# A change to a kernel

A Trainium2 kernel in raw Bass. Each change is traced through the code before it is run; then its result is given, and at the end why.

## The inputs

From the reference program:

~~~python
D_MODEL = 1024
BATCH = 1
SEQ = 128
DEPTH = 2
DEC_BATCH = 1
DEC_SEQ = 128
PAST_LEN = 128
GRID_W = 64
BLOCK = 128
WINDOW = 128
ROPE_BASE = 10000.0
A_HEADS = 8
A_KV_HEADS = 2
A_GROUP = A_HEADS // A_KV_HEADS
A_HEAD_DIM = 64
A_SCALE = A_HEAD_DIM ** -0.5
MLA_HEADS = 8
MLA_Q_RANK = 256
MLA_KV_RANK = 128
MLA_NOPE_DIM = 64
MLA_ROPE_DIM = 32
MLA_V_DIM = 64
MLA_SCALE = (MLA_NOPE_DIM + MLA_ROPE_DIM) ** -0.5
A_Q_W = A_HEADS * A_HEAD_DIM
A_KV_W = A_KV_HEADS * A_HEAD_DIM
AB_SPLITS = (A_Q_W, A_Q_W + A_KV_W, A_Q_W + 2 * A_KV_W,
             A_Q_W + 2 * A_KV_W + MLA_Q_RANK,
             A_Q_W + 2 * A_KV_W + MLA_Q_RANK + MLA_KV_RANK)
AB_IN_W = A_Q_W + 2 * A_KV_W + MLA_Q_RANK + MLA_KV_RANK + MLA_ROPE_DIM
AB_OUT_W = A_Q_W + MLA_HEADS * MLA_V_DIM
S5_WIDTH = D_MODEL
S5_GROUP_CH = 16
S5_GROUPS = S5_WIDTH // S5_GROUP_CH
S5_STATE = 64
N_EXPERTS = 64
TOP_K = 6
EXPERT_FF = 128
SHARED_FF = 128
ROUTED_SCALE = 2.5
N_EVEN = (DEPTH + 1) // 2
LN_EPS = 1e-5
~~~

The reference program's inputs, by name, type and shape:

~~~text
x_prompt: float32 [1, 128, 1024]
x_sample: float32 [1, 128, 1024]
c: float32 [1, 1024]
cache_attn_k: float32 [1, 1, 128, 2, 64]
cache_attn_v: float32 [1, 1, 128, 2, 64]
cache_mla_ckv: float32 [1, 1, 128, 128]
cache_mla_krope: float32 [1, 1, 128, 32]
state_ssm: float32 [1, 1, 2, 2, 64, 64]
c_ctx: float32 [1024]
ada_w: float32 [2, 1024, 6144]
ada_b: float32 [2, 6144]
ln_mix_g: float32 [2, 1024]
ln_mix_b: float32 [2, 1024]
ln_ffn_g: float32 [2, 1024]
ln_ffn_b: float32 [2, 1024]
w_in_ab: float32 [1, 1024, 1184]
attn_sink: float32 [1, 8]
mla_q_norm: float32 [1, 256]
mla_kv_norm: float32 [1, 128]
mla_w_uq: float32 [1, 256, 768]
mla_w_ukv: float32 [1, 128, 1024]
w_out_ab: float32 [1, 1024, 1024]
w_in_c: float32 [1, 1024, 1024]
s5_lam_re: float32 [1, 2, 64, 64]
s5_lam_im: float32 [1, 2, 64, 64]
s5_log_dt: float32 [1, 2, 64]
s5_b_re: float32 [1, 2, 64, 64, 16]
s5_b_im: float32 [1, 2, 64, 64, 16]
s5_c_re: float32 [1, 2, 64, 16, 64]
s5_c_im: float32 [1, 2, 64, 16, 64]
s5_d: float32 [1, 1024]
w_out_c: float32 [1, 1024, 2048]
router_w: float32 [2, 1024, 64]
router_bias: float32 [2, 64]
exp_w_gate: float32 [2, 64, 1024, 128]
exp_w_up: float32 [2, 64, 1024, 128]
exp_w_down: float32 [2, 64, 128, 1024]
sh_w_gate: float32 [2, 1024, 128]
sh_w_up: float32 [2, 1024, 128]
sh_w_down: float32 [2, 128, 1024]
~~~

## The kernel

This version passes the check below. Parts that the changes do not touch are left out, as marked.

~~~python
import math
from contextlib import ExitStack
import numpy as np
import concourse.bass as bass
from concourse import mybir
F32 = mybir.dt.float32
F32R = mybir.dt.float32r
U32 = mybir.dt.uint32
ALU = mybir.AluOpType
ACT = mybir.ActivationFunctionType
AX_X = mybir.AxisListType.X
P = 128
D = 1024
KD = D // P
TOK = 128
REQ = 2
# ... lines 17 to 29 left out
NE, TOPK, FF = 64, 6, 128
# ... lines 31 to 33 left out
RING = 4
SLOT = 3 * KD * FF
# ... lines 36 to 41 left out
RJ = REQ * NC5
NAT = G5 // 4
# ... lines 44 to 112 left out
R_TRI = 0
# ... lines 114 to 122 left out
def build(nc, t, outs):
# ... lines 124 to 126 left out
    with top:
        def sb(name, shape, dt=F32, scope=top):
            return scope.enter_context(nc.sbuf_tensor(name, shape, dt))
        layer_sems = []
        def sem(name):
            layer_sems.append(nc.alloc_semaphore(name=name))
            return layer_sems[-1]
        def lasting_sem(name):
            return nc.alloc_semaphore(name=name)
# ... lines 136 to 142 left out
        raw = [sb(f"raw{i}", [P, SLOT]) for i in range(RING)]
# ... lines 144 to 179 left out
        def part_slice(sp, w, k, slot, landed):
            l, part = PARTS[w]
            view = t["ada_w"][l].rearrange("(p k) n -> p k n", k=KD)
            sp.dma_start(slot, view[:, k, part * D:(part + 1) * D]).then_inc(landed, 16)
        def part_bias(sp, w, bias, landed):
            l, part = PARTS[w]
            for r in range(REQ):
                sp.dma_start(bias[r:P:32, :], t["ada_b"][l, part * D:(part + 1) * D].rearrange("(q n) -> q n", q=4)).then_inc(landed, 16)
        def part_product(pe, bank, k, slot, col=0, first=0, last=KD - 1):
# ... lines 189 to 201 left out
        def part_gate(sp, w, landed, tile=None):
# ... lines 203 to 205 left out
        class Modulate:
            def __init__(self, name, s, scope, columns_ready=None, channel=lambda k: slice(k, D, KD), hl=None):
# ... lines 208 to 214 left out
                self.lo = sem(name + "_low")
# ... lines 216 to 232 left out
            def vector(self, dve, between=None):
# ... lines 234 to 243 left out
                for r in range(REQ):
                    dve.wait_ge(self.hi[r], 1)
                    at = slice(r * TOK, (r + 1) * TOK)
                    dve.tensor_tensor(self.l[:, :, at], self.HT[:, :, at], self.h[:, :, at].bitcast(F32), ALU.subtract).then_inc(self.lo, 1)
# ... lines 248 to 251 left out
        class Norm:
# ... lines 253 to 267 left out
            def sync(self, sp):
                sp.dma_start(self.gb[:, 0, :], self.g_ap.partition_broadcast(P)).then_inc(self.landed, 16)
                sp.dma_start(self.gb[:, 1, :], self.b_ap.partition_broadcast(P)).then_inc(self.landed, 16)
            def vector(self, dve):
# ... lines 272 to 277 left out
                def summed(r):
                    dve_step(dve, dve.scalar_tensor_tensor(self.tmp[:, r, :], X[:, r, :], ALPHA, self.tmp[:, r, :], ALU.mult, ALU.add,
                                                           accum_out=self.st[:, r, 0:1]))
                    dve.tensor_scalar(self.st[:, r, 1:2], self.st[:, r, 0:1], 1.0 / D, None, ALU.mult).then_inc(self.mean, 1)
                    dve.tensor_scalar(self.st[:, r, 2:3], self.st[:, r, 0:1], -1.0 / D, None, ALU.mult).then_inc(self.mean, 1)
# ... lines 283 to 285 left out
                def scaled(r):
                    dve_step(dve, dve.scalar_tensor_tensor(X[:, r, :], self.tmp[:, r, :], self.st[:, r, 1:2], self.gb[:, 0, :],
                                                           ALU.subtract, ALU.mult))
                    rstd(r)
                    dve.scalar_tensor_tensor(X[:, r, :], X[:, r, :], self.rs[:, r, 1:2], self.gb[:, 1, :], ALU.mult, ALU.add).then_inc(self.done[r], 1)
# ... lines 291 to 301 left out
            def scalar(self, act):
                act.wait_ge(s_eps, 1)
                act_step(act, act.activation(self.rs[:, 0, 3:4], eps[:, 0:1], ACT.Sqrt))
                for r in range(REQ):
                    act.wait_ge(self.mean, 2 * r + 2)
                    act.activation(PS[:, self.banks[2 * r]:self.banks[2 * r] + 2, :].rearrange("p b n -> p (b n)"), self.tmp[:, r, :], ACT.Square,
                                   bias=self.st[:, r, 2:3], accum_out=self.mv[:, r, 0:1]).then_inc(self.var, 1)
                    act.wait_ge(self.var, r + 1)
                    act.activation(self.rs[:, r, 0:1], self.mv[:, r, 0:1], ACT.Sqrt, bias=eps[:, 0:1], scale=1.0 / D).then_inc(self.std, 1)
        class Project:
            def __init__(self, name, w, width, count, bank, lh, ll, scope, evac):
# ... lines 313 to 316 left out
                self.landed = [sem(f"{name}_landed{i}") for i in range(RING)]
                self.hi, self.lo = sem(name + "_high"), sem(name + "_low")
                self.mm = sem(name + "_multiplied")
                self.ready = [sem(f"{name}_out{r}") for r in range(REQ)]
            def raw(self, b):
                return raw[b % RING][:, 0:KD * self.width].rearrange("p (k n) -> p k n", k=KD)
            def load(self, sp, b):
                sp.dma_start(self.raw(b), self.view[:, :, b * self.width:(b + 1) * self.width]).then_inc(self.landed[b % RING], 16)
            act_between = dve_between = pe_before = lambda self, eng, b: None
            fresh = None
# ... lines 327 to 336 stand in the diff
                if b == 0 and self.half_hi:
                    act.activation(self.wh[0][:, 0:KD // 2, :], self.raw(0)[:, 0:KD // 2, :], ACT.Copy).then_inc(self.half_hi, 1)
                    act.activation(self.wh[0][:, KD // 2:, :], self.raw(0)[:, KD // 2:, :], ACT.Copy).then_inc(self.hi, 1)
                    return
                act.activation(self.wh[b % 2][:, :, :], self.raw(b), ACT.Copy).then_inc(self.hi, 1)
            def low(self, dve, b):
                if b == 0 and self.half_hi:
                    dve.wait_ge(self.half_hi, 1)
                    dve.tensor_tensor(self.wl[0][:, 0:KD // 2, :], self.raw(0)[:, 0:KD // 2, :], self.wh[0][:, 0:KD // 2, :].bitcast(F32),
                                      ALU.subtract).then_inc(self.half_lo, 1)
                    dve.wait_ge(self.hi, 1)
                    dve.tensor_tensor(self.wl[0][:, KD // 2:, :], self.raw(0)[:, KD // 2:, :], self.wh[0][:, KD // 2:, :].bitcast(F32),
                                      ALU.subtract).then_inc(self.lo, 1)
                    return
                dve.wait_ge(self.hi, b + 1)
                dve.tensor_tensor(self.wl[b % 2][:, :, :], self.raw(b), self.wh[b % 2][:, :, :].bitcast(F32),
                                  ALU.subtract).then_inc(self.lo, 1)
# ... lines 354 to 369 left out
            def tensor(self, pe):
                for b in range(self.count):
# ... lines 372 to 374 left out
                    else:
                        pe.wait_ge(self.lo, b + 1)
                    for r in range(REQ):
                        out = self.bank(b, r)
                        if b == 0 and self.fresh:
                            at = slice(r * TOK, r * TOK + TOK)
                            pe.wait_ge(self.fresh.hi[r], 1)
                            for k in range(KD):
                                if r == 0 and k == KD // 2:
                                    pe.wait_ge(self.lo, 1)
                                pe.matmul(out, self.lh[:, k, at], self.wh[0][:, k, :], start=(k == 0), stop=False, skip_group_check=True)
                                pe.matmul(out, self.lh[:, k, at], self.wl[0][:, k, :], start=False, stop=False, skip_group_check=True)
                            pe.wait_ge(self.fresh.lo, r + 1)
# ... lines 388 to 398 left out
        class Turn:
            def __init__(self, name, src, oh, ol):
                self.src, self.oh, self.ol = src, oh, ol
                self.turned, self.hi, self.lo = sem(name + "_turned"), sem(name + "_high"), sem(name + "_low")
# ... lines 403 to 414 left out
            def vector(self, dve):
                for q in range(4):
                    dve.wait_ge(self.hi, q + 1)
                    at = (slice(None), slice(q % 2 * 4, q % 2 * 4 + 4), slice(q // 2 * TOK, q // 2 * TOK + TOK))
                    dve.tensor_tensor(self.ol[at], PS[:, q, :].rearrange("p (k t) -> p k t", k=4), self.oh[at].bitcast(F32),
                                      ALU.subtract).then_inc(self.lo, 1)
# ... lines 421 to 516 left out
        class S5Tables:
# ... lines 518 to 538 left out
            def load(self, sp):
                sp.dma_start(self.par[:, :, :], t["s5_par"]).then_inc(self.landed, 16)
                sp.dma_start(self.x0[:, :, :, :].rearrange("p a i q -> p (a i q)"), t["s5_x0"]).then_inc(self.landed, 16)
            def store(self, sp):
# ... lines 543 to 546 left out
                sp.dma_start(sc_d, self.sc[:, :]).then_inc(s5_spilled, 16)
# ... lines 548 to 573 left out
            def vector(self, dve):
                S, CX, R = self.S, self.CX, self.R
# ... lines 576 to 628 left out
            def more(self, dve):
                CX = self.CX
# ... lines 631 to 645 left out
            def tables(self, act):
                CX, pk, sc = self.CX, self.pk, self.sc
# ... lines 648 to 668 left out
            def gpsimd(self, pool):
                CX = self.CX
# ... lines 671 to 697 left out
        def mixer0(project_in, project_out_holder):
            proj, merged = project_in.proj, project_in.merged
            ring, ring_landed = project_in.ring, project_in.ring_landed
            ckv, kcv, krc, norms, sink = project_in.ckv, project_in.kcv, project_in.krc, project_in.norms, project_in.sink
            landed = project_in.inputs_landed
            with ExitStack() as scope:
# ... lines 704 to 714 left out
                w_landed, w_used = [sem(f"mix0_slice_landed{j}") for j in range(RING)], sem("mix0_slices_used")
# ... lines 716 to 718 left out
                def mix0_slice(sp, k):
                    sp.dma_start(raw[k % RING][:, 0:2 * D], w_view[:, k, 0:2 * D]).then_inc(w_landed[k % RING], 16)
                with nc.Block() as block:
                    @block.sync
                    def _(sp):
# ... lines 724 to 733 left out
                        for k in range(RING, KD):
                            sp.wait_ge(w_used, k - RING + 1)
                            mix0_slice(sp, k)
                            if k == RING:
                                sp.wait_ge(b_zero, 2)
                                for r in range(REQ):
                                    sp.dma_start(bias0[r:P:32, :], t["ada_b"][0, 0:2 * D].rearrange("(q n) -> q n", q=4)).then_inc(b_landed, 16)
                        for j in range(RING):
                            sp.wait_ge(w_used, RING + j + 1)
# ... lines 743 to 753 left out
                        sp.wait_ge(pr.p.lo, 1)
                        sp.dma_start(raw[0][:, 0:2 * H * QK].rearrange("p (k n) -> p k n", k=2),
                                     t["mla_w_uq"][0].rearrange("(p k) n -> p k n", k=2)).then_inc(pr.uq_landed, 16)
                        sp.dma_start(raw[0][:, 2 * H * QK:2 * H * QK + H * (NOPE + VD)], t["mla_w_ukv"][0]).then_inc(pr.uq_landed, 16)
                        s5.store(sp)
                    @block.tensor
                    def _(pe):
                        pe.wait_ge(cond_ready, 1)
                        for k in range(KD):
                            pe.wait_ge(w_landed[k % RING], 16 * (k // RING + 1))
# ... lines 764 to 811 left out
            with ExitStack() as scope:
# ... lines 813 to 844 left out
                def part(pe, w, bank):
                    for k in range(KD):
                        pe.wait_ge(ring_landed[k], 16 * (w + 1))
                        part_product(pe, bank, k, ring[k]).then_inc(r_used, 1)
# ... lines 849 to 917 left out
                with nc.Block() as block:
# ... lines 919 to 1004 left out
                    def _(pe):
# ... lines 1006 to 1038 left out
                        for i in range(6):
# ... lines 1040 to 1043 left out
                            pe.matmul(PS[:, bank, :], ckvT[:, i // 2, :], raw[0][:, w0:w0 + 512], start=True, stop=True).then_inc(kv_mm, 1)
# ... lines 1045 to 1079 left out
        class EarlyParts:
# ... lines 1081 to 1087 left out
            def load(self, sp):
                for k in range(SIDE):
                    part_slice(sp, 4, k, self.more[k], self.landed)
                sp.dma_start(self.pick[:, :], t["pick"][:, 0:P]).then_inc(self.bias_landed, 16)
                for n in range(2):
                    l, part = PARTS[4 + n]
                    sp.dma_start(self.bias[0:4, n, :], t["ada_b"][l, part * D:(part + 1) * D].rearrange("(q n) -> q n", q=4)).then_inc(self.bias_landed, 16)
                    sp.dma_start(self.bias[4:8, n, :], t["pick"][4:8, P:P + 256]).then_inc(self.bias_landed, 16)
                for k in range(SIDE):
                    sp.wait_ge(part_used, SIDE * 3 + k + 1)
                    part_slice(sp, 5, k, self.in0.ring[k], part_landed[k])
# ... lines 1099 to 1105 left out
            def first(self, pe):
                for k in range(KD):
                    pe.wait_ge(part_landed[k], 16 * 4)
                    part_product(pe, 7, k, self.in0.ring[k]).then_inc(part_used, 1)
            def rest(self, pe):
                pe.wait_ge(self.bias_landed, 16 * 5)
                for n in range(2):
# ... lines 1113 to 1115 left out
                    for k in range(KD):
                        if n:
                            pe.wait_ge(part_landed[k], 16 * 5)
                        part_product(pe, n, k, (self.in0.ring if n else self.more)[k], last=KD).then_inc(part_used, 1)
# ... lines 1120 to 1133 left out
        def run_layer0():
            first_own = len(layer_sems)
            with ExitStack() as outer:
# ... lines 1137 to 1146 left out
                w_out = LateProject("w_out_ab", t["w_out_ab"][0], 256, 4,
                                    lambda b, r: PS[:, 4 + 2 * r + b // 2, b % 2 * 256:b % 2 * 256 + 256], None, None, None)
                mixer0(in0, w_out)
                with ExitStack() as scope:
# ... lines 1151 to 1157 left out
                    w_out.pe_before = lambda pe, b: pe.wait_ge(part_ready, 4) if b == 2 else None
                    norm = Norm("ln_mix0", 0, 0, [4, 5, 6, 7], lambda e, r: e.wait_ge(w_out.mm, 8), scope, t["ln_mix_g"][0:1, :], t["ln_mix_b"][0:1, :],
                                tmp=in0.merged)
                    with nc.Block() as block:
                        @block.sync
                        def _(sp):
                            parts.load(sp)
                            norm.sync(sp)
                            for j in range(RING):
                                sp.wait_ge(w_out.lo, j + 1)
# ... lines 1168 to 1170 left out
                        def _(pe):
                            turn.tensor(pe)
                            parts.first(pe)
                            pe.wait_ge(turn.lo, 4)
# ... lines 1175 to 1190 left out
        class LateProject(Project):
            def __init__(self, name, w, width, count, bank, lh, ll, evac, landed=None):
                self.name, self.width, self.count, self.bank, self.lh, self.ll, self.evac = name, width, count, bank, lh, ll, evac
                self.view = w.rearrange("(p k) n -> p k n", k=KD)
                self.landed = landed or [sem(f"{name}_landed{i}") for i in range(RING)]
                self.hi, self.lo = sem(name + "_high"), sem(name + "_low")
# ... lines 1197 to 1202 left out
        class SideParts:
# ... lines 1204 to 1207 left out
            def load(self, eng, m):
                part_slice(eng, W_SIDE + m // SIDE, m % SIDE, self.ring[:, m % RING, :], part_landed[m % RING])
# ... lines 1210 to 1251 left out
            def tensor(self, pe, i):
# ... lines 1253 to 1255 left out
                for m in (2 * i, 2 * i + 1):
                    n, y = divmod(m, SIDE)
                    pe.wait_ge(part_landed[y % RING], 16 * SIDE // RING * n + 16 * (RING_PARTS + y // RING + 1))
                    part_product(pe, 2, y, self.ring[:, y % RING, :], 256, 2 * i % SIDE, 2 * i % SIDE + 1).then_inc(part_used, 1)
# ... lines 1260 to 1441 left out
        class Channels:
# ... lines 1443 to 1446 left out
            def tensor(self, pe):
                for r in range(REQ):
                    for half in range(2):
                        for i in range(4):
                            k = half * 4 + i
                            mm = pe.transpose(PS[:, 2 * r + half, i * P:(i + 1) * P], X[:, r, k:D:KD], ident)
# ... lines 1453 to 1467 left out
        class SparseMoe:
            BASE = NE // 4
            SPREAD = [4, 9, 0, 6, 10, 2, 7, 11, 1, 5, 8, 3]
            ORDER = [0, 1, 2, 3] + [g for n, x in enumerate(SPREAD) for g in (NE // 4 + x, 4 + n)]
            STEPS = NT // 4
            def __init__(self, l):
                self.l = l
                self.up_landed = [sem(f"moe{l}_up_landed{i}") for i in range(3)]
                self.down_landed = [sem(f"moe{l}_down_landed{i}") for i in range(3)]
                self.extra_up_landed = [sem(f"moe{l}_extra_up_landed{i}") for i in range(2)]
                self.extra_down_landed = [sem(f"moe{l}_extra_down_landed{i}") for i in range(2)]
            def expert(self, e):
                return t["exp_gate_up"][self.l, e], t["exp_w_down"][self.l, e]
            def load_up(self, sp, tile, source, landed):
# ... lines 1482 to 1487 stand in the diff
                self.load_down(sp, raw[j], down, self.down_landed[0])
            def extra(self, i):
                return self.ORDER[i] >= self.BASE
            def earlier(self, i):
                return sum(1 for x in range(i) if self.extra(x) == self.extra(i))
            def run(self, prefetch, final):
                l, order, steps = self.l, self.ORDER, self.STEPS
# ... lines 1495 to 1501 stand in the diff
                    if l:
                        shared_at, side, s5 = 10, None, None
                        HT = columns(ring[11][:, 0:2 * D])
                        xg = [columns(G[:, i, :, :].rearrange("p r d -> p (r d)")) for i in range(2)]
                    else:
                        shared_at, side = 7, SideParts(scope)
                        spare = sb(n + "columns", [P, 2 * D], F32, scope)
# ... lines 1509 to 1511 left out
                    shared = ring[shared_at]
                    mod = Channels(n + "mod", 2, HT, (ffn1_columns if l else ffn0_columns, 64))
                    xh = sb(n + "x_high", [P, REQ, KD, P], F32R, scope)
                    xl = sb(n + "x_low", [P, REQ, KD, P], F32R, scope)
# ... lines 1516 to 1522 stand in the diff
                    early = xg[0][:, :, :].rearrange("p k t -> p (k t)")
                    two = lambda ap: ap.rearrange("p (r e) -> p r e", r=REQ)
                    rw = early[:, 0:512].rearrange("p (k e) -> p k e", k=KD)
                    rb = early[:, 512:512 + NE]
                    sel, away = two(early[:, 640:768]), two(early[:, 768:896])
                    sc, mask, gt = two(sg[:, :]), two(hid[:, :]), two(hT[:, :])
# ... lines 1529 to 1541 left out
                    names = ("route_landed", "router_landed", "shared_up_landed", "shared_down_landed", "scored", "scores", "turned_back", "x_back",
                             "x_low", "shared_up", "shared_act", "shared_hid", "shared_down", "masked", "placed", "places", "places_turned", "placesT",
                             "slots", "gates", "gates_turned", "gatesT", "counts", "offsets", "extras", "extra_mm", "extra_ready",
                             "gathered", "xg_act", "xg_dve", "slots_turned", "slotsT", "up", "silu", "hidden", "hid_turned", "hidT",
                             "y", "y_high", "y_low", "combined", "first_request_done", "gate_column")
                    s = {k: sem(n + k) for k in names}
                    rows_of = lambda ap: ap[:, 0:2 * D].rearrange("p (r d) -> p r d", r=REQ)
                    rest = (ring[4], ring[5], ring[6]) if l else (spare, xg[0][:, :, :].rearrange("p k t -> p (k t)"), ring[4])
                    gate_rows_of = rows_of(rest[2]) if l else xh[:, :, :, :].bitcast(F32).rearrange("p r k t -> p r (k t)")
                    norm = Norm(f"ln_ffn{l}", l, 1, [4, 5, 6, 7],
                                lambda e, r: e.wait_ge(*((s["combined"], steps) if r else (s["first_request_done"], 1))), scope,
                                t["ln_ffn_g"][l:l + 1, :], t["ln_ffn_b"][l:l + 1, :],
                                tmp=rows_of(rest[0]), gb=rows_of(rest[1]), gate=gate_rows_of, small=route[:, R_TRI:R_TRI + 36])
                    ups = lambda i, q: tile(i, q)[:, 0:2 * D].rearrange("p (a k f) -> p k a f", a=2, k=KD)
# ... lines 1556 to 1558 left out
                    with nc.Block() as block:
                        @block.sync
                        def _(sp):
                            sp.dma_start(rw, t["router_w"][l].rearrange("(p k) e -> p k e", k=KD)).then_inc(s["router_landed"], 16)
                            sp.dma_start(rb, t["router_bias"][l:l + 1, :].partition_broadcast(P)).then_inc(s["router_landed"], 16)
                            for a, k in enumerate(("sh_w_gate", "sh_w_up")):
                                sp.dma_start(shared[:, a * D:(a + 1) * D], t[k][l].rearrange("(p k) f -> p (k f)", k=KD)).then_inc(s["shared_up_landed"], 16)
                            sp.dma_start(route[:, :], t["route"]).then_inc(s["route_landed"], 16)
                            self.load_down(sp, shared, t["sh_w_down"][l], s["shared_down_landed"])
                            if side:
                                side.first(sp)
                                s5.first(sp)
                            for i in range(1, steps):
                                if self.extra(i):
# ... lines 1573 to 1584 stand in the diff
                            sp.wait_ge(s["y"], 2 * (steps - 2))
                            if l:
                                part_gate(sp, 9, gate_landed[1][1], norm.gate)
                            norm.sync(sp)
                            if side:
                                s5.into_stored(sp)
                            if prefetch:
                                sp.wait_ge(s["y"], 2 * steps - 2)
                                for j in range(RING):
# ... lines 1594 to 1603 left out
                        def _(pool):
# ... lines 1605 to 1612 left out
                            def rows(i, q, at, table, landed):
                                j = 4 * (order[i] - self.BASE) + q
                                pool.indirect_dma_start(tile(i, q)[:, at], None, table, bass.IndirectOffsetOnAxis(ap=rows_at[:, j:j + 1], axis=0),
                                                        bounds_check=DEPTH * NE * P - 1, oob_is_err=False).then_inc(landed[self.earlier(i) % 2], 16)
                            for i in range(steps):
                                if not self.extra(i):
                                    continue
                                pool.wait_ge(s["up"], i - before + 1)
                                for q in range(4):
                                    rows(i, q, slice(0, 2 * D), pair_rows, self.extra_up_landed)
# ... lines 1623 to 1626 left out
                        def _(act):
# ... lines 1628 to 1630 left out
                            act.activation(sc, PS[:, 0, 0:REQ * NE].rearrange("p (r e) -> p r e", r=REQ), ACT.Sigmoid).then_inc(s["scores"], 1)
# ... lines 1632 to 1650 left out
                            for i in range(steps):
# ... lines 1652 to 1654 left out
                                act.wait_ge(s["up"], i + 1)
# ... lines 1656 to 1668 left out
                                for h in range(2):
                                    act.wait_ge(s["y"], 2 * i + h + 1)
                                    copy(Yh[:, h * 512:h * 512 + 512], PS[:, h, :]).then_inc(s["y_high"], 1)
# ... lines 1672 to 1677 left out
                        def _(dve):
# ... lines 1679 to 1734 left out
                            for i in range(steps):
# ... lines 1736 to 1758 left out
                                for h in range(2):
                                    dve.wait_ge(s["y_high"], 2 * i + h + 1)
                                    at = slice(h * 512, h * 512 + 512)
                                    tt(Yl[:, at], PS[:, h, :], Yh[:, at].bitcast(F32), ALU.subtract).then_inc(s["y_low"], 1)
# ... lines 1763 to 1773 left out
                        def _(pe):
# ... lines 1775 to 1834 left out
                            def combine(i):
                                pe.wait_ge(s["y_low"], 2 * i + 2)
# ... lines 1837 to 1846 left out
                            for i in range(steps):
# ... lines 1848 to 1864 left out
                                seen = self.earlier(i)
                                if self.extra(i):
                                    pe.wait_ge(self.extra_up_landed[seen % 2], 64 * (seen // 2 + 1))
                                else:
                                    pe.wait_ge(self.up_landed[seen % 3], 64 * (seen // 3 + 1))
# ... lines 1870 to 1874 left out
                                mm.then_inc(s["up"], 1)
# ... lines 1876 to 1890 left out
                                if p < last_pair:
                                    pe.wait_ge(s["slots"], 2 * p + 4)
                                    wait(pe, s["y_low"], 2 * i)
# ... lines 1894 to 1913 left out
                                if self.extra(i):
                                    pe.wait_ge(self.extra_down_landed[seen % 2], 64 * (seen // 2 + 1))
                                else:
                                    pe.wait_ge(self.down_landed[seen % 3], 64 * (seen // 3 + 1))
                                for h in range(2):
                                    if p < last_pair:
                                        pe.wait_ge(s["xg_dve" if h else "xg_act"], 2 * p + 3 + g)
                                    for q in range(4):
                                        mm = pe.matmul(PS[q * SLOTS:(q + 1) * SLOTS, h, :], hT[:, q * SLOTS:(q + 1) * SLOTS],
                                                       tile(i, q)[:, 2 * D + h * 512:2 * D + h * 512 + 512], start=True, stop=True, skip_group_check=True)
# ... lines 1924 to 1928 left out
                            combine(steps - 1)
        def run_layer1():
            with ExitStack() as scope:
                w_in = LateProject("w_in_c", t["w_in_c"][0], 256, 4, lambda b, r: PS[:, (2 * b + r) % 8, 0:256], None, None, None, w_in_c_landed)
# ... lines 1933 to 1952 stand in the diff
                HSt = sb("s5_end_t", [P, P], F32, scope)
                for pj in (w_in, w_out):
                    pj.wh = [split[:, 2 * i, :, :] for i in range(2)]
                    pj.wl = [split[:, 2 * i + 1, :, :] for i in range(2)]
                w_in.lh, w_in.ll, w_in.fresh = mod.h, mod.l, mod
                w_out.lh, w_out.ll = mod.h, mod.l
                Z = scans[:, 0:4096].rearrange("p (j x) -> p j x", j=NC5)
                XN = scans[:, 4096:8192]
                u_rows = mod.HT[:, :, :].rearrange("p k t -> p (k t)").rearrange("p (r d) -> p r d", r=REQ)
# ... lines 1962 to 1970 stand in the diff
                        return raw[a // 3][:, 2048:3072] if a % 3 == 0 else raw[a // 3][:, (a % 3 - 1) * 1024:a % 3 * 1024]
                    return N1[:, (a - 12) * 1024:(a - 11) * 1024]
                def ft(a):
                    return raw[a // 3][:, a % 3 * 1024:(a % 3 + 1) * 1024] if a < 12 else N1[:, (a - 12) * 1024:(a - 11) * 1024]
                def inside_matrix(a, q):
                    return inside_home[q].rearrange("p (s a c) -> p s a c", s=CH, a=NAT)[:, ::-1, a, :]
                def y_at(a, q):
                    return PS[q * RJ:(q + 1) * RJ, a // 4, a % 4 * CC:(a % 4 + 1) * CC]
# ... lines 1979 to 1986 left out
                in_mm, x_ready, xn_ready = sem("s5_inside_multiplied"), sem("s5_state_ready"), sem("s5_state_columns")
                y_mm, ends, end_t, end_s = sem("s5_y_multiplied"), sem("s5_ends"), sem("s5_ends_turned"), sem("s5_ends_sb")
                yv, yt_mm = [sem("s5_y_rows_act"), sem("s5_y_rows_dve")], sem("s5_y_turned")
                gelu, g_hi, g_lo = sem("gelu_ready"), sem("gelu_high"), sem("gelu_low")
                sigm, glu = sem("gate_sigmoid"), sem("glu_ready")
                def evac(eng, b, r):
                    src = PS[:, (2 * b + r) % 8, 0:256].rearrange("p (a c) -> p c a", c=C5)
                    dst = u_rows[:, r, 256 * b:256 * b + 256].rearrange("p (c a) -> p c a", c=C5)
                    if b == 0 and r == 0:
                        eng.wait_ge(mod.lo, 2)
# ... lines 1997 to 2004 left out
                with nc.Block() as block:
                    @block.sync
                    def _(sp):
                        part_gate(sp, 6, gate_landed[1][0])
                        sp.dma_start(sc[:, :], sc_d).then_inc(sc_landed, 16)
                        sp.dma_start(N1[:, :].rearrange("p (a x) -> p a x", a=4), et_d[:, 12:16, :]).then_inc(et_tail, 16)
                        def into(j):
                            sp.wait_ge(w_in.lo, j + 1)
                            sp.dma_start(raw[j][:, 0:2048].rearrange("p (a x) -> p a x", a=2), et_d[:, 3 * j + 1:3 * j + 3, :]).then_inc(et_landed[j], 16)
                        def rows(b):
                            for r in range(REQ):
                                lo = b * RJ + r * NC5
                                sp.wait_ge(w_in.ready[r], b + 1)
                                sp.dma_start(V[lo:lo + NC5, :].rearrange("p (s x) -> p s x", s=CH), u_rows[:, r, 256 * b:256 * b + 256]).then_inc(v_landed[b], 16)
# ... lines 2019 to 2035 left out
                        for j in range(RING):
                            sp.dma_start(raw[j][:, :].rearrange("p (a x) -> p a x", a=3), f_d[:, 3 * j:3 * j + 3, :]).then_inc(f_landed[j], 16)
                        sp.dma_start(N1[:, :].rearrange("p (a x) -> p a x", a=4), f_d[:, 12:16, :]).then_inc(f_landed[4], 16)
                        sp.wait_ge(in_mm, 1)
                        norm.sync(sp)
                        for j in range(RING):
                            sp.wait_ge(y_mm, 3 * j + 3)
                            w_out.load(sp, j)
# ... lines 2044 to 2053 stand in the diff
                        def chunks(b):
                            pe.wait_ge(v_landed[b], 32)
                            if b < 2:
                                pe.wait_ge(w_in.ready[b], 1)
                            else:
                                pe.wait_ge(w_in.ready[b - 2], 2)
                            for a in range(NAT):
                                quarter = slice(b * RJ, (b + 1) * RJ)
                                mm = pe.transpose(PS[:, b, a * RJ:(a + 1) * RJ], V[quarter, a:2048:NAT], ident[quarter, quarter])
# ... lines 2063 to 2071 left out
                        for h in range(8):
                            bank = z_bank(h)
                            for a in (2 * h, 2 * h + 1):
                                pe.wait_ge(et_tail if a >= 12 else et_landed[a // 3] if a % 3 else et_prefetched[a // 3], 16)
                                e = et(a).rearrange("p (q i d x) -> p q i d x", q=4, i=2, d=2)
                                for d, u in ((0, U), (1, Ur)):
# ... lines 2078 to 2088 left out
                        for a in range(NAT):
                            for q in range(4):
                                if a == 0 and q in (0, 3):
                                    pe.wait_ge(m_landed[q // 3], 16 if q else 48)
                                mm = pe.matmul(y_at(a, q).rearrange("p (s c) -> p s c", s=CH), U[:, a, q, :], inside_matrix(a, q), start=(a % 4 == 0),
                                               stop=False, skip_group_check=True)
                        mm.then_inc(in_mm, 1)
# ... lines 2096 to 2098 left out
                        for a in range(NAT):
# ... lines 2100 to 2107 left out
                            mm.then_inc(y_mm, 1)
                        pe.wait_ge(end_s, 1)
                        for half in range(2):
# ... lines 2111 to 2114 left out
                            mm.then_inc(yt_mm, 1)
                        w_out.order = (0, 2, 4, 6, 1, 3, 5, 7)
                        w_out.pe_before = lambda pe, b: pe.wait_ge(g_lo, 1) if b == 0 else None
                        w_out.pe_half = lambda pe, b, r: pe.wait_ge(g_lo, 2) if b == 0 and r == 0 else None
                        w_out.tensor(pe)
                    @block.scalar
                    def _(act):
# ... lines 2122 to 2124 left out
                        def chunks(b):
                            act.wait_ge(u_mm, b + 1)
                            copy(U[:, :, b, :], PS[:, b, :].rearrange("p (a x) -> p a x", a=NAT)).then_inc(u_ready, 1)
# ... lines 2128 to 2141 left out
                        for j in range(NC5):
                            src = sc[:, 512:768] if j == 0 else X5[:, j % 2, :]
                            wait(act, x_ready, j)
                            for lo, at in ((0, j), (64, NC5 - 1 - j)):
                                copy(columns[lo:lo + 64, :, at], src[lo:lo + 64, :]).then_inc(xn_ready, 1)
                        act.wait_ge(end_t, 1)
                        copy(HSt[:, :], PS[:, 7, 0:P]).then_inc(end_s, 1)
                        for b in (0, 2):
                            act.wait_ge(y_mm, 4 * b + 4)
# ... lines 2151 to 2153 left out
                        for half in range(2):
                            act.wait_ge(yt_mm, half + 1)
# ... lines 2156 to 2160 left out
                        act.wait_ge(w_out.mm, 16)
# ... lines 2162 to 2170 left out
                    def _(dve):
# ... lines 2172 to 2174 left out
                        def chunks(b):
                            dve.wait_ge(u_ready, b + 1)
                            copy(Ur[:, :, b, :].rearrange("p a (r j) -> p a r j", r=REQ),
                                 U[:, :, b, :].rearrange("p a (r j) -> p a r j", r=REQ)[:, :, :, ::-1]).then_inc(ur_ready, 1)
# ... lines 2179 to 2192 left out
                        for j in range(NC5):
# ... lines 2194 to 2196 left out
                            if j < NC5 - 1:
                                dve.tensor_tensor(A5[:, 1, :], A, sc[:, 0:256], ALU.mult)
                                dve_step(dve, dve.tensor_tensor(grid(A5[:, 2, :]), grid(A)[:, :, ::-1, :], grid(sc[:, 256:512]), ALU.mult))
# ... lines 2200 to 2202 left out
                            else:
# ... lines 2204 to 2206 left out
                                l0, l1 = [sc[:, 768 + 128 * i:896 + 128 * i].rearrange("p (a i q) -> p a i q", a=NAT, i=2) for i in range(2)]
# ... lines 2208 to 2210 left out
                        for b in (1, 3):
                            dve.wait_ge(y_mm, 4 * b + 4)
                            y_rows(copy, b).then_inc(yv[1], 1)
                            if b == 1:
                                w_out.low(dve, 0)
# ... lines 2216 to 2221 left out
                        w_out.vector(dve, 1)
                        for r in range(REQ):
                            for n in range(2):
                                dve.wait_ge(sigm, 2 * r + n + 1)
                                dve.tensor_tensor(glu_sb[:, r, n * 512:n * 512 + 512], PS[:, 4 * r + n, :], sig[:, r, n * 512:n * 512 + 512],
                                                  ALU.mult).then_inc(glu, 1)
                        norm.vector(dve)
        w_in_c_landed = [lasting_sem(f"w_in_c_landed{i}") for i in range(RING)]
        et_prefetched = [lasting_sem(f"s5_et_prefetched{i}") for i in range(RING)]
        def load_w_in_c(sp, j):
            view = t["w_in_c"][0].rearrange("(p k) n -> p k n", k=KD)
            sp.dma_start(raw[j][:, 0:KD * 256].rearrange("p (k n) -> p k n", k=KD), view[:, :, j * 256:(j + 1) * 256]).then_inc(w_in_c_landed[j], 16)
            sp.dma_start(raw[j][:, 2048:3072], et_d[:, 3 * j, :]).then_inc(et_prefetched[j], 16)
# ... lines 2235 to 2240 stand in the diff
        else:
            moes[0].run(load_w_in_c, False)
# ... lines 2243 to 2248 stand in the diff
_INS = ['x_prompt', 'x_sample', 'c', 'cache_attn_k', 'cache_attn_v', 'cache_mla_ckv', 'cache_mla_krope', 'state_ssm', 'c_ctx',
        'ada_w', 'ada_b', 'ln_mix_g', 'ln_mix_b', 'ln_ffn_g', 'ln_ffn_b', 'w_in_ab', 'attn_sink', 'mla_q_norm', 'mla_kv_norm',
        'mla_w_uq', 'mla_w_ukv', 'w_out_ab', 'w_in_c', 's5_lam_re', 's5_lam_im', 's5_log_dt', 's5_b_re', 's5_b_im', 's5_c_re',
        's5_c_im', 's5_d', 'w_out_c', 'router_w', 'router_bias', 'exp_w_gate', 'exp_w_up', 'exp_w_down', 'sh_w_gate', 'sh_w_up',
# ... lines 2253 to 2274 left out
~~~

## The check

Each version is built for the chip and then run in the instruction-level simulator with its race detector on. The run must end, and the outputs must be finite and agree with the reference within bounds. A version can fail by a data race, a semaphore race, a deadlock, NaN or inf, wrong values, a read of memory that it has not written, or a refusal by the build. The simulator fills memory that was never written with NaN and refuses most reads of bytes that still belong to an earlier tile.

## Change 1, to the kernel above

~~~diff
--- before.py
+++ after.py
@@ -327,10 +327,12 @@
             half_hi = half_lo = None
             order = tuple(range(KD))
             pe_half = lambda self, pe, b, r: None
+            def load_after(self, sp, b):
+                sp.wait_ge(self.lo, b - RING + 1)
+                self.load(sp, b)
             def sync(self, sp):
                 for b in range(RING, self.count):
-                    sp.wait_ge(self.lo, b - RING + 1)
-                    self.load(sp, b)
+                    self.load_after(sp, b)
             def high(self, act, b):
                 act.wait_ge(self.landed[b % RING], 16 * (b // RING + 1))
                 wait(act, self.mm, 2 * (b - 1))
@@ -1482,6 +1484,11 @@
                 sp.dma_start(tile[:, 0:2 * D], source).then_inc(landed, 16)
             def load_down(self, sp, tile, source, landed):
                 sp.dma_start(tile[:, 2 * D:3 * D], source).then_inc(landed, 16)
+            def load_ahead(self, sp, i, q):
+                seen, slot = self.earlier(i), self.ahead[i - 1][:, q, :]
+                up, down = self.expert(4 * self.ORDER[i] + q)
+                self.load_up(sp, slot, up, self.up_landed[seen % 3])
+                self.load_down(sp, slot, down, self.down_landed[seen % 3])
             def load_weights(self, sp, it, j):
                 up, down = self.expert(j)
                 self.load_up(sp, raw[j], up, self.up_landed[0])
@@ -1495,7 +1502,14 @@
                 n = f"moe{l}_"
                 last_pair = steps // 2 - 1
                 with ExitStack() as scope:
-                    ring = raw + [sb(f"{n}tile{q}", [P, SLOT], F32, scope) for q in range(8 if l else 4)]
+                    if l:
+                        sb(n + "first_tiles", [P, 4, SLOT], F32, scope)
+                        Yh = sb(n + "y_high", [P, D], F32R, scope)
+                        sb(n + "later_tiles", [P, 4, SLOT], F32, scope)
+                        ring = raw + [x[:, q, :] for x in self.ahead for q in range(4)]
+                    else:
+                        ring = raw + [sb(f"{n}tile{q}", [P, SLOT], F32, scope) for q in range(4)]
+                        Yh = sb(n + "y_high", [P, D], F32R, scope)
                     tile = lambda i, q: ring[(4 * i + q) % len(ring)]
                     before = len(ring) // 4
                     columns = lambda ap: ap.rearrange("p (k t) -> p k t", k=KD)
@@ -1516,7 +1530,7 @@
                     xf = xg[1][:, :, :].rearrange("p k t -> p (k t)").rearrange("p (r k t) -> p r k t", r=REQ, k=KD)
                     S = [sb(f"{n}slots{i}", [P, REQ, 2 * P], F32R, scope) for i in range(2)]
                     ST = [sb(f"{n}slotsT{i}", [P, REQ * TOK], F32R, scope) for i in range(2)]
-                    Yh, Yl = sb(n + "y_high", [P, D], F32R, scope), sb(n + "y_low", [P, D], F32R, scope)
+                    Yl = sb(n + "y_low", [P, D], F32R, scope)
                     sg, hid, hT = [sb(n + k, [P, P], F32, scope) for k in ("silu", "hid", "hidT")]
                     gc = sb(n + "gate_columns", [P, 2], F32, scope)
                     route = sb(n + "route", [P, R_W], F32, scope)
@@ -1573,12 +1587,15 @@
                                     continue
                                 g, seen = 4 * order[i], self.earlier(i)
                                 wait(sp, s["up"], i - before + 1)
-                                for q in range(4):
+                                if l and i == 1:
+                                    continue
+                                own = range(2, 4) if l and i == 2 else range(4)
+                                for q in own:
                                     if 4 * i + q == shared_at:
                                         sp.wait_ge(s["shared_up"], 1)
                                     self.load_up(sp, tile(i, q), self.expert(g + q)[0], self.up_landed[seen % 3])
                                 wait(sp, s["y"], 2 * (i - before + 1))
-                                for q in range(4):
+                                for q in own:
                                     if 4 * i + q == shared_at:
                                         sp.wait_ge(s["shared_down"], 1)
                                     self.load_down(sp, tile(i, q), self.expert(g + q)[1], self.down_landed[seen % 3])
@@ -1933,20 +1950,22 @@
                 w_out = LateProject("w_out_c", t["w_out_c"][0], 256, 8,
                                     lambda b, r: PS[:, 4 * r + b // 2, b % 2 * 256:b % 2 * 256 + 256], None, None, None)
                 w_out.view = t["w_out_c"][0].rearrange("(k p) n -> p k n", p=P)
+                V = sb("s5_rows", [P, 2048], F32, scope)
+                N1 = sb("s5_into_or_from", [P, 4 * 1024], F32, scope)
+                U = sb("s5_u", [P, NAT, 4, RJ], F32, scope)
+                sc = sb("s5_scan_sb", [P, 1024], F32, scope)
+                Ur = sb("s5_u_reversed", [P, NAT, 4, RJ], F32, scope)
                 with ExitStack() as early:
                     Zr = sb("s5_z_rows", [P, NAT, 2, P], F32, early)
                     scans = sb("s5_z_and_states", [P, 8192], F32, early)
+                with ExitStack() as ahead:
+                    moes[1].ahead.append(sb("moe1_later_tiles_ahead", [P, 4, SLOT], F32, ahead))
                 hl = sb("mix1_mod_HThl", [P, 2, KD, REQ * TOK], F32R, scope)
                 split = sb("s5_splits", [P, 4, KD, 256], F32R, scope)
                 mod = Modulate("mix1_mod", 0, scope, columns_ready=(mix1_columns, 64), hl=hl)
-                V = sb("s5_rows", [P, 2048], F32, scope)
                 MF = sb("s5_inside", [P, 2 * 2048], F32, scope)
                 tap_rows = taps[:, :, :, :].rearrange("p s a c -> p (s a c)")
                 inside_home = [MF[:, 0:2048], MF[:, 2048:4096], tap_rows, V[:, :]]
-                N1 = sb("s5_into_or_from", [P, 4 * 1024], F32, scope)
-                U = sb("s5_u", [P, NAT, 4, RJ], F32, scope)
-                Ur = sb("s5_u_reversed", [P, NAT, 4, RJ], F32, scope)
-                sc = sb("s5_scan_sb", [P, 1024], F32, scope)
                 X5 = sb("s5_states", [P, 2, 256], F32, scope)
                 A5 = sb("s5_sums", [P, 3, 256], F32, scope)
                 HS = sb("s5_end", [P, P], F32, scope)
@@ -1962,9 +1981,9 @@
                 Gf = mod.HT
                 V2 = Ur[:, :, :, :].rearrange("p a q x -> p (a q x)").rearrange("p (s x) -> p s x", s=CH)
                 sig = Gf[:, :, :].rearrange("p k t -> p (k t)").rearrange("p (r n) -> p r n", r=REQ)
-                glu_sb = tap_rows.rearrange("p (r n) -> p r n", r=REQ)
+                glu_sb = MF[:, 2048:4096].rearrange("p (r n) -> p r n", r=REQ)
                 norm = Norm("ln_mix1", 1, 0, [0, 1, 4, 5], lambda e, r: e.wait_ge(glu, 2 * r + 2), scope, t["ln_mix_g"][1:2, :], t["ln_mix_b"][1:2, :],
-                            tmp=MF[:, 2048:4096].rearrange("p (r d) -> p r d", r=REQ), gb=MF[:, 0:2048].rearrange("p (r d) -> p r d", r=2))
+                            tmp=glu_sb, gb=MF[:, 0:2048].rearrange("p (r d) -> p r d", r=2))
                 norm.source = lambda r, n: glu_sb[:, r, n * 512:n * 512 + 512]
                 def et(a):
                     if a < 12:
@@ -2044,10 +2063,23 @@
                         sp.wait_ge(end_s, 1)
                         for i in range(2):
                             store(sp, ssm_out[0, 0][:, i, :, :].rearrange("d g p -> g d p"), HSt[i * G5:(i + 1) * G5, :].rearrange("g (d p) -> g d p", d=2))
-                        w_out.sync(sp)
+                        w_out.load_after(sp, 4)
+                        sp.wait_ge(in_mm, 1)
+                        moes[1].load_ahead(sp, 1, 0)
+                        w_out.load_after(sp, 5)
+                        sp.wait_ge(y_mm, NAT)
+                        moes[1].load_ahead(sp, 1, 1)
+                        w_out.load_after(sp, 6)
+                        moes[1].load_ahead(sp, 1, 2)
+                        w_out.load_after(sp, 7)
+                        sp.wait_ge(yt_mm, 2)
+                        moes[1].load_ahead(sp, 1, 3)
                         for j in range(RING):
                             sp.wait_ge(w_out.lo, 5 + j)
                             moes[1].load_weights(sp, 0, j)
+                        sp.wait_ge(w_out.mm, 16)
+                        for q in range(2):
+                            moes[1].load_ahead(sp, 2, q)
                     @block.tensor
                     def _(pe):
                         mod.tensor(pe)
@@ -2235,6 +2267,8 @@
         moes = [SparseMoe(0)]
         run_layer0()
         late = ExitStack()
+        with ExitStack() as ahead:
+            first_tiles = sb("moe1_tiles_ahead", [P, 4, SLOT], F32, ahead)
         taps = sb("s5_taps", [P, CH, NAT, C5], F32, late)
         if LAYERS == 1:
             moes[0].run(None, True)
@@ -2243,6 +2277,7 @@
             nc.clear_and_free_semaphores(layer_sems)
             nc.all_engine_barrier()
             moes.append(SparseMoe(1))
+            moes[1].ahead = [first_tiles]
             run_layer1()
             late.close()
             moes[1].run(None, True)
~~~

### Trace

1. Hunks in order.
 - `load_after` splits one trip out of `Project.sync`; it uses `lo` and raw.
 - `load_ahead(i, q)` fills `ahead[i-1][:, q, :]`, incrementing `up_landed[seen % 3]` and `down_landed[seen % 3]`.
 - For l=1, `ring` becomes raw plus slices of the two `ahead` tensors. The moe1 placeholders hold their bytes, with `Yh` between them.
 - `Yh` leaves its old line.
 - The moe1 sync loop skips i=1 and loads only q=2,3 at i=2.
 - Layer 1: V, N1, U, sc and Ur move to the front; `moe1_later_tiles_ahead` is taken and freed before `hl`.
 - `glu_sb` moves from the taps to `MF[:, 2048:4096]`, shared with the norm's `tmp`.
 - The layer-1 queue interleaves `load_ahead` with the w_out loads.
 - `first_tiles` is taken and freed just before `taps`, and `moes[1].ahead = [first_tiles]`.

2. Do the addresses agree? Let B be the stack top after layer 0. SLOT = 3·8·128 = 3072 floats, 12 KiB, so `first_tiles` is B..B+48K. The taps hold 2048 floats (the old `glu_sb` view split them as two rows of 1024), B..B+8K. RJ is 32, since four quarters of RJ fill 128 partitions; NAT=16. V is 8K to 16K, N1 16K to 32K, U (16·4·32 floats) 32K to 40K, sc 40K to 44K, Ur 44K to 52K. Zr takes 52K to 68K and scans 68K to 100K. After they are freed, the later tiles take 52K to 100K; hl takes 52K to 68K and split 68K to 100K. In moe1, after `late.close()`, placeholders give B..48K, `Yh` 4 KiB to 52K, then 52K to 100K. Both ahead tensors therefore lie exactly inside reserved bytes.

3. Do writer and reader use one name? `ring` takes `x[:, q, :] for x in self.ahead`, so index 4..7 is `ahead[0]` and 8..11 is `ahead[1]`. `tile(1, q)` is ring[4+q] and `tile(2, q)` is ring[8+q], the slots that `load_ahead(1, q)` and `load_ahead(2, q)` write. The list exists before `run_layer1()` appends to it. The handles match.

4. Do the counts add up in moe1? ORDER begins 0,1,2,3, none extra, so `earlier(1)`=1 and `earlier(2)`=2. PE waits 64 on `up_landed[1]`: four ahead loads of 16 give 64. For i=2, two ahead and two of `own` give 64. The down counts are the same. The semaphores are created after `clear_and_free_semaphores(layer_sems)`, and no clear stands between `run_layer1()` and `moes[1].run`. No partial count is waited on, which matters because the Trainium skill's DMA page says that intermediate values prove nothing about landed bytes.

5. Slot 0 of ahead[0] is B..12K: up lands on the taps, down on the first half of V. Are these still read? `inside_home` uses taps for q=2 and V for q=3; these are PE reads in the loop ending `mm.then_inc(in_mm, 1)`. The queue has `sp.wait_ge(in_mm, 1)` just before. The TensorE page says that matmuls finish in program order, so every earlier transpose of V is done too. Another taps user was `glu_sb`, and the diff moves it to MF. `V2` is a view of Ur, not V. Closed by the `in_mm` wait.

6. Slots 1 and 2 cover 12K to 36K: V's second half, all N1, U's first half. N1 is last read as `ft(a)` for a=12..15; each of 16 trips ends `mm.then_inc(y_mm, 1)`, and the queue waits `y_mm >= NAT`, 16. U is read by the inside matmuls before `in_mm`, and by DVE for Ur, which precedes the scan products. Does slot 2 lack its own wait? It comes after the same y_mm wait on the same queue, so it is covered.

7. Slot 3 covers 36K to 48K: U, sc, half of Ur. Ur becomes V2 for y rows, whose transposes give `yt_mm`, two increments; the queue waits 2. For sc, ACT reads `sc[:, 512:768]` at j=0 before `xn_ready`; DVE reads `l0, l1` in the last trip. The increment of `ends` stands in left-out lines, but its chain runs to `end_t`, `end_s`, and the queue has already waited `end_s`; DVE is in order. Nothing printed reads sc later.

8. Slots 0 and 1 of ahead[1] cover 52K to 76K: hl and the first quarter of split, which is `wh[0]`. Late w_out use: PE reads `mod.h`, `mod.l` and the splits until the last of 16 `mm` increments; DVE's `low` read of wh precedes `lo`, which the matmuls need. `sp.wait_ge(w_out.mm, 16)` stands before both loads. `act.wait_ge(w_out.mm, 16)` elsewhere confirms that 16 is the end. `mod.HT`, where sig lives, is allocated after split, above 100K, so the sigmoid tail is untouched. The 16 count covers it.

9. Is the shared `glu_sb`/`tmp` legal? MF's upper half was `inside_home[1]`, read before `in_mm`; DVE writes glu after the whole y path. All four glu products are written before `norm.vector(dve)` starts. The norm's source-to-tmp lines are left out; with `source(r, n)` and `tmp[:, r, ...]` the same columns, an elementwise step in place keeps its values, and `summed` already runs tmp onto itself. The parameter loads go to `MF[:, 0:2048]`, disjoint. No fault shows here.

10. Can the queue lock up? Order: load 4 (lo ≥ 1), in_mm, load 5 (lo ≥ 2), y_mm 16, load 6 (lo ≥ 3), load 7 (lo ≥ 4), yt_mm 2, raw reloads at lo 5..8, mm 16. First trip: lo=1 comes from `w_out.low(dve, 0)` at b=1, fed by blocks 0..3 loaded earlier. `y_mm` 16 needs only the f tables, issued before. `yt_mm` needs y rows and `end_s`, no w_out block above 3. Last trip: lo=8 needs block 7, issued before the reloads. mm 16 needs no later DMA. No cycle.

11. The moe1 loop: at i=1, `wait(sp, s["up"], -1)` is a helper with a non-positive count, as before; then `continue`. At i=2, q=2 is 4·2+2=10=`shared_at`, so the `shared_up` and `shared_down` waits survive, and q=3 still follows them, protecting HT in ring[11]. The ring[8] and ring[9] loads now start earlier, but the printed early moe1 users take ring[10], ring[11], xg and G. ring[4..6] serve the norm only near the end, after the printed `y` wait.

12. Space: moe1 holds the same tiles as before; layer 1 reorders names; `first_tiles` is freed at once. Operands stay F32 DMA destinations over 128 partitions, stepping within the row. `Yh` exists on both branches before use.

13. The riskiest new access is `load_ahead(1, 3)` over sc and Ur, closed by `sp.wait_ge(yt_mm, 2)` with the earlier `end_s` wait. Next is the in-place norm, partly unseen. Every traced alias has a wait naming its last reader, so the forecast is a pass; the remaining risk lies in left-out readers and in the allocator's placement.

Verdict before the run: it passes the check (chance of passing: 83 in 100).

### Result

The version passed the check. It also gave the right result on a Trainium2 chip.

## Why change 1 passed

A near version read memory that it had not written, or went out of bounds:

~~~text
RuntimeError: Attempt to read data for sbuf tensor moe1_first_tiles (id: 113) accessed memory that's potentially conflicting with
  - moe1_tiles_ahead (line 129, 
~~~

From that version to this one:

~~~diff
--- before.py
+++ after.py
@@ -1504,8 +1504,8 @@
                 with ExitStack() as scope:
                     if l:
-                        first_tiles = sb(n + "first_tiles", [P, 4, SLOT], F32, scope)
+                        sb(n + "first_tiles", [P, 4, SLOT], F32, scope)
                         Yh = sb(n + "y_high", [P, D], F32R, scope)
-                        later_tiles = sb(n + "later_tiles", [P, 4, SLOT], F32, scope)
-                        ring = raw + [x[:, q, :] for x in (first_tiles, later_tiles) for q in range(4)]
+                        sb(n + "later_tiles", [P, 4, SLOT], F32, scope)
+                        ring = raw + [x[:, q, :] for x in self.ahead for q in range(4)]
                     else:
                         ring = raw + [sb(f"{n}tile{q}", [P, SLOT], F32, scope) for q in range(4)]
~~~

The queue in `run_layer1` loads MoE weights before the MoE's own scope exists. `load_ahead` writes through `self.ahead[i - 1][:, q, :]`, that is through `moe1_tiles_ahead` and `moe1_later_tiles_ahead`. The MoE then reserves the same bytes again as `sb(n + "first_tiles", ...)` and `sb(n + "later_tiles", ...)`. The offsets above the layer's base B agree: 0 to 48 KiB, then 4 KiB of `Yh`, then 52 to 100 KiB.

The line most easily got wrong is the one that names the reader: `ring = raw + [x[:, q, :] for x in self.ahead for q in range(4)]`. The near version built `ring` from the new handles instead. Its message says that a read for `moe1_first_tiles` touched memory potentially conflicting with `moe1_tiles_ahead`. So, by the message, the checker goes by the tensor that wrote the bytes, not by the address alone. Matching addresses were not enough. The message is cut short; only this pair is named.

The other risk is overwriting live data. `sp.wait_ge(in_mm, 1)`, `sp.wait_ge(y_mm, NAT)`, `sp.wait_ge(yt_mm, 2)` and `sp.wait_ge(w_out.mm, 16)` stand before the early loads. What the near version would do on a chip is not run.

The trace in hindsight. Step 3 decided it, with step 2's offsets, which recount correctly. Step 3 matched the handles without stating that the checker refuses the other name at the same address; the near run adds that.

Step 10 is false in "`y_mm` 16 needs only the f tables": PE first runs the inside matmuls, which wait on `m_landed` (48, then 16), and the scan's states are needed too. The no-deadlock finding stands.

Step 7's chain through `ends` and step 9's norm in place rest on left-out lines. The pass, on the simulator and the chip, leaves no fault seen there.

To carry over. When a load is moved ahead of the scope that reserves its bytes, check that the later reader uses the handle that the load wrote, as well as that the offsets agree and each earlier reader of those bytes is waited for.
